# A change to a kernel

A Trainium2 kernel in raw Bass. Each change is traced through the code before it is run; then its result is given, and at the end why.

## The inputs

From the reference program:

~~~python
D_MODEL = 1024
BATCH = 1
SEQ = 512
DEPTH = 1
MIX_WIDTH = D_MODEL
HEAD_DIM = 64
ATT_WIDTH = MIX_WIDTH // 2
ATT_HEADS = ATT_WIDTH // HEAD_DIM
IDX_HEADS = 4
IDX_DIM = HEAD_DIM
TOPK_MAX = 256
Q_BLOCK = 128
ROPE_THETA = 10000.0
INDEXER_SCALE = (IDX_HEADS ** -0.5) * (IDX_DIM ** -0.5)
SSD_WIDTH = MIX_WIDTH - ATT_WIDTH
SSD_HEAD_DIM = 64
SSD_HEADS = SSD_WIDTH // SSD_HEAD_DIM
SSD_GROUPS = 2
D_STATE = 64
CONV_WIDTH = 4
CONV_CH = SSD_WIDTH + 2 * SSD_GROUPS * D_STATE
CHUNK = 128
N_GROUPS_MOE = 4
EXPERTS_PER_GROUP = 4
N_EXPERTS = N_GROUPS_MOE * EXPERTS_PER_GROUP
TOP_K_IN_GROUP = 2
EXPERT_FF = 256
ALPHA = (2 * DEPTH) ** 0.25
BETA = (8 * DEPTH) ** -0.25
LN_EPS = 1e-5
IN_SPLIT_SIZES = (ATT_WIDTH, HEAD_DIM, HEAD_DIM, IDX_HEADS * IDX_DIM, IDX_DIM, IDX_HEADS, SSD_WIDTH, CONV_CH, SSD_HEADS)
IN_WIDTH = sum(IN_SPLIT_SIZES)
IN_SPLIT_POINTS = tuple(int(v) for v in np.cumsum(IN_SPLIT_SIZES)[:-1])
DEPTH_2 = 2
MEM_LEN = 256
RNN_WIDTH = D_MODEL
def setup_inputs(seed=0):
    out = dict(first_inputs(seed))
    for name, value in second_inputs(seed + 1).items():
        if name != "x":
            out[name + "_2"] = value
    return out
def setup_inputs(seed=0):
    import zlib
    import numpy as np
    out = dict(_drawn_inputs(seed))
    spreads = {}
    factors = {'conv_b': 5.777,
     'b_route_group': 18.599,
     'b_route_expert': 8.0,
     'conv_b_2': 6.6,
     'b_rg_2': 200.0,
     'b_ig_2': 64.0,
     'sinks_2': 24.508}
    for name, (base, spread) in spreads.items():
        noise = np.random.default_rng([zlib.crc32(name.encode()), seed]).standard_normal(out[name].shape)
        drawn = base * np.exp(spread * noise) if base else spread * noise
        out[name] = jnp.asarray(drawn.astype(out[name].dtype))
    for name, factor in factors.items():
        out[name] = (out[name] * factor).astype(out[name].dtype)
    return out
~~~

## The kernel

This version passes the check below. Parts that the changes do not touch are left out, as marked.

~~~python
from contextlib import ExitStack
import numpy as np
import concourse.bass as bass
from concourse import mybir
ALU = mybir.AluOpType
ACT = mybir.ActivationFunctionType
F32 = mybir.dt.float32
F32R = mybir.dt.float32r
AX = mybir.AxisListType
P = 128
T = 512
NT = T // P
D = 1024
KD = D // P
HD = 64
# ... lines 16 to 18 left out
A_HEADS, I_HEADS, TOPK = 8, 4, 128
# ... lines 20 to 41 left out
PHASE_SEMS = ("params_landed", "act_link", "dve_link",
# ... lines 43 to 47 left out
              "scores", "scores_read", "maxima", "probs", "sink_exp", "probs_t", "probs_t_copied", "values", "values_read",
# ... lines 49 to 92 left out
def build(nc, A, out):
    KB = 1024
    top = [(nc.sbuf_base + 63) // 64 * 64]
    def place(name, shape, dtype=F32, offset=None):
        size = 4 * int(np.prod(shape[1:]))
        if offset is None:
            offset, top[0] = top[0], (top[0] + size + 63) // 64 * 64
        else:
            offset = arena + offset * KB
        return nc.alloc_sbuf_tensor_at(name, shape, dtype, offset=offset)
# ... lines 103 to 112 left out
    tap_bias = place("tap_bias", [P, KD])
    gate_bias = place("gate_bias", [P, 2, KD])
    lam = place("lam", [P, 8, KD])
    sink = place("sink", [P, Q_HEADS2])
    stats = place("stats", [P, NT, 2, 6])
# ... lines 118 to 127 stand in the diff
    short = place("short", [P, 1])
    sp = place("sp", [P, 8, 32])
    dt_raw = place("dt_raw", [P, 32])
    dt_a = place("dt_a", [P, 32])
    head_in = place("head_in", [P, 4, 8])
# ... lines 133 to 142 left out
    for name, width in CONSTS:
        consts[name] = const[:, at:at + width]
        at += width
    ident = consts["ident"]
    ps = nc.alloc_psum_tensor("ps", [P, 8, 512], F32)
# ... lines 148 to 150 left out
    sc1 = place("sc1", [P, 2, 2, T], F32, 46)
    pt1 = place("pt1", [P, 2, 2, T], F32, 54)
    ot1 = place("ot1", [P, NT, D], F32, 62)
    vt1 = place("vt1", [P, NT, HD], F32, 78)
# ... lines 155 to 178 left out
    sc2 = place("sc2", [P, 2, 2, 256], F32, 26)
    pt2 = place("pt2", [P, 2, 2, 256], F32, 30)
# ... lines 181 to 193 left out
    mt = place("mt", [P, 2, D], F32, 0)
# ... lines 195 to 208 left out
    UNITS1 = [(i, p) for i in range(NT) for p in range(A_HEADS // 2)]
    UNITS2 = [(i, p) for i in range(NT) for p in range(Q_HEADS2 // 2)]
    UNITS3 = [(i, p) for i in range(NT) for p in range(X_HEADS // 2)]
    def width1(unit):
        return (unit[0] + 1) * P
    def width2(unit):
# ... lines 215 to 220 stand in the diff
        s = {name: sem(name) for name in PHASE_SEMS}
        nums = sorted(v.num for v in s.values())
        assert nums == list(range(nums[0], nums[0] + len(nums)))
        phase_range = range(nums[0], nums[-1] + 1)
        raw_landed = [sem(f"raw_landed{i}") for i in range(RING)]
# ... lines 226 to 241 left out
        def f_pair(v, c0, width=256):
            for h in range(2):
                yield v[:, 4 * h:4 * h + 4, c0:c0 + width]
# ... lines 245 to 247 left out
        def slabs_first():
            w = view(A["w_in"][0])
# ... lines 250 to 256 left out
            yield from rows(view(A["w_out"][0]), range(KD))
            yield view(A["w_route"][0])
        def expert_up(e):
            for w in (A["w_gate"], A["w_up"]):
                yield from f_pair(view(w[0][e]), 0)
        def expert_down(e):
            v = view(A["w_down"][0][e])
            for h in range(2):
                yield v[:, :, 512 * h:512 * h + 512]
        def layer_slabs(l):
            w = view(A["w_in_2"][l])
            for c0 in [*range(QQ0, KK0, 256), KK0]:
                yield from f_pair(w, c0)
            for p in range(4):
                yield from f_pair(w, GATT0 + 256 * p)
                yield from f_pair(view(A["w_br_attn_2"][l]), 256 * p)
            for p in range(4):
                yield from f_pair(w, XR0 + 256 * p)
            for name in ("w_rg_2", "w_ig_2"):
                v = A[name][l].rearrange("b (k p) n -> p (b k) n", p=P)
# ... lines 277 to 280 left out
            for p in range(4):
                yield from f_pair(w, GRNN0 + 256 * p)
                yield from f_pair(view(A["w_br_rnn_2"][l]), 256 * p)
            yield from rows(view(A["w_out_2"][l]), range(KD))
            for p in range(4):
                yield from f_pair(view(A["ckv_w_2"][l]), 256 * p)
            yield from rows(view(A["ckv_w_2"][l]), range(KD), D)
            for p in range(4):
                yield from f_pair(view(A["cq_w_2"][l]), 256 * p)
            yield from rows(view(A["co_w_2"][l]), range(KD))
            wi, wo = view(A["ffn_wi_2"][l]), view(A["ffn_wo_2"][l])
# ... lines 292 to 297 left out
        def _(sync):
            slab = Count()
            def load(src):
                slot = slab.n % RING
                if slab.looped or slab.n >= RING:
                    sync.wait_ge(lo_done, slab.at(1 - RING))
                    if slab.looped:
                        sync.sem_inc(loads_begun, 1)
                k, n = src.shape[1], src.shape[2]
                sync.dma_start(w_raw[:, slot, :k * n].rearrange("p (k n) -> p k n", k=k), src)\
                    .then_inc(raw_landed[slot], 16)
                slab.n += 1
            for src in [*slabs_first(), *expert_up(0)]:
                load(src)
            assert slab.n == N_FIRST + 4
            with sync.Fori(0, EXPERTS - 1) as e:
                slab.enter(e * N_EXPERT)
                for src in [*expert_up(e + 1), *expert_down(e)]:
                    load(src)
            slab.leave()
            slab.n += (EXPERTS - 2) * N_EXPERT
            for src in expert_down(EXPERTS - 1):
                load(src)
            assert slab.n == L_BASE
            with sync.Fori(0, LAYERS) as l:
                slab.enter(l * N_LAYER)
                for src in layer_slabs(l):
                    load(src)
# ... lines 326 to 330 left out
        def _(pool):
            def low(slot, value):
                pool.wait_ge(hi_done, value)
                pool.tensor_tensor(w_lo[:, slot, :], w_raw[:, slot, :], w_hi[:, slot, :].bitcast(F32),
                                   ALU.subtract).then_inc(lo_done, 1)
# ... lines 336 to 341 left out
        def _(pe):
            slab, phase = Count(), Count()
            used_later = [False]
            def mm(o, a, b, first=True, last=True, inc=None):
                ins = pe.matmul(o, a, b, start=first, stop=last)
                if inc is not None:
                    assert not used_later[0]
                    ins.then_inc(s[inc], 1)
                elif used_later[0]:
                    ins.then_inc(slab_used, 1)
                    used_later[0] = False
                return ins
            def flip(o, a, inc=None):
                n = a.shape[0]
                ins = pe.transpose(o, a, ident[:n, :n])
                if inc is not None:
                    assert not used_later[0]
                    ins.then_inc(s[inc], 1)
                elif used_later[0]:
                    ins.then_inc(slab_used, 1)
                    used_later[0] = False
# ... lines 363 to 376 left out
            def three(o, ah, al, bh, bl, first, last, inc=None):
                mm(o, ah, bh, first, False)
                mm(o, al, bh, False, False)
                return mm(o, ah, bl, False, last, inc)
            def three_t(o, xh, xl, wh, wl, first, last, inc=None):
                mm(o, xh, wh, first, False)
                mm(o, xh, wl, False, False)
                return mm(o, xl, wh, False, last, inc)
            def pair_f(banks, xh, xl, width=256, nt=T, inc="products"):
                for h in range(2):
                    slot = take()
                    for c, m in enumerate((P, width - P)):
                        for kk in range(4):
                            k, col, end = 4 * h + kk, kk * width + c * P, kk == 3
# ... lines 391 to 408 left out
            def narrow_t(bank, width, step, inc):
                slot = take()
                for t in range(NT):
                    for k in range(KD):
                        tk, wk = slice(t * P, t * P + P), slice(k * width, k * width + width)
                        three_t(ps[:, bank, t * step:t * step + width], x_hi[:, k, tk], x_lo[:, k, tk],
# ... lines 415 to 417 left out
            def to_features(src, tiles=NT):
                for k in range(KD):
                    for t in range(tiles):
                        flip(ps[:, k, t * P:t * P + P], src[:, t, k * P:k * P + P],
                             "transposed" if t == tiles - 1 else None)
            def normed_to_features():
                flush()
                pe.wait_ge(s["summed"], NT)
                for t in range(NT):
                    pe.wait_ge(s["normalised"], t + 1)
# ... lines 428 to 459 stand in the diff
            for p in range(4):
                pair_f((2 * p, 2 * p + 1), x_hi, x_lo, 196 if p == 3 else 256)
            barrier()
            for j, c in enumerate((0, 1, 2, 3, 5, 6)):
                mm(ps[:, j, :], consts["rot1"], pf[:, c, :], inc="products")
            mm(ps[:, 6, :], consts["dup"], pf[:, 4, :], inc="products")
            mm(ps[:, 7, :], consts["duprot"], pf[:, 4, :], inc="products")
            pe.wait_ge(s["banks_read"], 1)
            mm(ps[:, 0, :], consts["dup"][:68, :], pf[:68, 7, :], inc="products")
            pe.wait_ge(s["banks_read"], 2)
            mm(ps[:, 1, :], consts["duprot"][:68, :], pf[:68, 7, :], inc="products")
            pe.wait_ge(s["banks_read"], 3)
            for t in range(NT):
                flip(ps[:, 2, t * P:t * P + P], pf[:, 4, t * P:t * P + P], "products" if t == NT - 1 else None)
            pe.wait_ge(s["banks_read"], 4)
            for t in range(NT):
                flip(ps[:, 3, t * P:t * P + 68], pf[:68, 7, t * P:t * P + P], "products" if t == NT - 1 else None)
            barrier()
            for i in range(1, NT):
                for h in range(I_HEADS):
# ... lines 480 to 482 left out
                    mm(ps[:, h, 0:(i + 1) * P], pf[b:b + HD, 5 + h // 2, i * P:i * P + P],
                       pf[b:b + HD, 7, 0:(i + 1) * P], inc="scores")
# ... lines 485 to 498 left out
            used_later[0] = True
            barrier()
            def scores1(u, unit):
                i, p = unit
                for h in range(2):
# ... lines 504 to 510 stand in the diff
                for t in range(NT):
                    flip(ps[:, c, t * P:t * P + P], xc1[:, c, t * P:t * P + P], "transposed" if t == NT - 1 else None)
            pe.wait_ge(s["sp_done"], 1)
            mm(ps[:, 5, 0:32], consts["tri"], dt_a[:, :])
            mm(ps[:, 6, 0:32], consts["one"], dt_a[:, :], inc="cumulated")
            barrier()
            for c in range(NT):
                tk = slice(c * P, c * P + P)
                for g in range(S_GROUPS):
# ... lines 520 to 523 left out
                    mm(ps[:, g, 0:P], xc1[r, 4, tk], xc1[r, 5, tk])
                    for h in range(4):
                        col = c * 8 + g * 4 + h
                        mm(ps[:, 2 + g, h * P:h * P + P], dt_a[:, col:col + 1].broadcast_to([P, P]), consts["tri"],
# ... lines 528 to 530 left out
                for g in range(S_GROUPS):
                    r = slice(HD * g, HD * g + HD)
                    mm(ps[:, 5 + 2 * g, 0:256], xc1[r, 5, tk], prev[r, :])
                    mm(ps[r, 6, 0:256], bt1[:, c, g * HD:g * HD + HD], xdec[:, c, g * 256:g * 256 + 256])
                for g in range(S_GROUPS):
                    pe.wait_ge(s["decayed"], 2 * c + g + 1)
                    for h in range(4):
                        q = (g * 4 + h) * HD
                        mm(ps[:, 4, q:q + HD], lm[:, g, h, :], xdt[:, c, q:q + HD],
                           inc="chunk_products" if (h == 3 and g == 1) else None)
            barrier()
            to_features(ot1)
# ... lines 543 to 579 left out
            with pe.Fori(0, LAYERS) as l:
# ... lines 581 to 589 left out
                for c in range(8):
                    mm(ps[:, c, :], consts["rot2"], qf[:, c, :], inc="products")
                pe.wait_ge(s["banks_read"], 1)
                mm(ps[:, 0, :], consts["rot2"], kr[:, :], inc="products")
                pe.wait_ge(s["banks_read"], 2)
                for t in range(NT):
                    flip(ps[:, 1, t * P:t * P + P], vr[:, t * P:t * P + P], "products" if t == NT - 1 else None)
                pe.wait_ge(s["turned"], 9)
                mm(ps[:, 2, :], consts["swap"], ks[:, 0, :], inc="products")
                barrier()
                def scores2(u, unit):
                    i, p = unit
                    lo, w = max(i - 1, 0) * P, width2(unit)
                    for h in range(2):
                        b = HD * h
                        mm(ps[:, 2 * (u % 2) + h, 0:w], qf[b:b + HD, p, i * P:i * P + P],
                           ks[b:b + HD, 0 if p // 4 == h else 1, lo:lo + w], inc="scores" if h == 1 else None)
                def values2(unit, h, j):
                    kv = HD * (unit[1] // 4)
                    return vt2[:, max(unit[0] - 1, 0) + j, kv:kv + HD]
                attention(UNITS2, width2, sc2, pt2, scores2, values2)
# ... lines 611 to 641 left out
                for p in range(4):
                    pair_f((2 * p, 2 * p + 1), x_hi, x_lo)
                barrier()
                gated(yh, yl)
                barrier()
# ... lines 647 to 653 stand in the diff
                    pair_f((2 * p, 2 * p + 1), mem_h, mem_l, nt=MEM)
                pe.wait_ge(s["evacuated"], 4)
                rows_t(mem_h, mem_l, KD, tiles=2)
                barrier()
                for p in range(4):
                    pair_f((2 * p, 2 * p + 1), x_hi, x_lo)
                barrier()
                def scores3(u, unit):
                    i, p = unit
                    for h in range(2):
                        for k in range(2):
                            c = 2 * (2 * p + h) + k
                            mm(ps[:, 2 * (u % 2) + h, 0:MEM], qc[:, c, i * P:i * P + P], kc[:, c, :],
                               k == 0, k == 1, "scores" if (h == 1 and k == 1) else None)
                def values3(unit, h, j):
                    head = 2 * unit[1] + h
                    return vc[:, j, 256 * head:256 * head + 256]
                attention(UNITS3, width3, sc3, pt3, scores3, values3)
# ... lines 672 to 693 left out
        def _(act):
            slab, phase = Count(), Count()
            links = [0]
            def link(ins):
                links[0] += 1
                ins.then_inc(s["act_link"], 1)
                act.wait_ge(s["act_link"], links[0])
# ... lines 701 to 706 left out
            def split(count, end=None):
                for _ in range(count):
# ... lines 709 to 714 left out
                    act.activation(w_hi[:, n % RING, :], w_raw[:, n % RING, :], ACT.Copy).then_inc(hi_done, 1)
                    slab.n += 1
            def load(*pairs):
                for dst, src in pairs:
                    act.dma_start(dst, src).then_inc(s["params_landed"], 16)
            def high_parts(hi, nt=T, affine=None):
                for k in range(KD):
                    act.wait_ge(s["transposed"], k + 1)
                    if affine is None:
                        act.activation(hi[:, k, 0:nt], ps[:, k, 0:nt], ACT.Copy).then_inc(s["hi_ready"], 1)
                        continue
                    g, b = affine(k)
                    if k >= 2:
# ... lines 728 to 755 stand in the diff
                act.wait_ge(s["sp_sum"], 1)
                act.activation(log, u, ACT.Ln).then_inc(s["sp_log"], 1)
            def per_feature(name, l):
                return A[name + "_f"][l]
            def load_norm(g, b, l):
                load((gain[:, 0, :], A[g][l].partition_broadcast(P)), (gain[:, 1, :], A[b][l].partition_broadcast(P)),
# ... lines 762 to 768 left out
            act.dma_start(const[:, :], A["tables"]).then_inc(start, 16)
            act.dma_start(res[:, :, :], A["x"][0].rearrange("(t p) d -> p t d", p=P)).then_inc(start, 16)
# ... lines 771 to 774 left out
            for j in range(8):
                m = 68 if j == 7 else P
                act.wait_ge(s["products"], j + 1)
                act.activation(pf[:m, j, :], ps[:m, j, :], ACT.Copy).then_inc(s["evacuated"], 1)
# ... lines 779 to 783 left out
            act.activation(vt1[:, :, :], tv[:, :, HD:2 * HD], ACT.Copy)
            act.wait_ge(s["products"], 12)
            tw = ps[:, 3, :].rearrange("p (t n) -> p t n", t=NT)
            act.activation(iw[:, :, :], tw[:, :, 64:68], ACT.Copy, scale=IDX_SCALE)
            barrier()
            for i in range(1, NT):
                w = (i + 1) * P
                for h in range(I_HEADS):
                    act.wait_ge(s["scores"], 4 * (i - 1) + h + 1)
# ... lines 793 to 795 left out
            for j in range(6):
                act.wait_ge(s["products"], j + 1)
                act.activation(pf[:, 8 + j, :], ps[:, j, :], ACT.Copy).then_inc(s["evacuated"], 1)
# ... lines 799 to 801 left out
            act.activation(dt_raw[:, :], ps[:, 6, 0:32], ACT.Copy)
# ... lines 803 to 805 left out
                act.activation(zt[:, t, :], ps[:, t, :], ACT.Silu)
            barrier()
            load((taps[:, :, 0:6], per_feature("conv_w", 0)),
                 (tap_bias[:, 0:6], per_feature("conv_b", 0)),
                 (head_in[:, 0, :], A["dt_bias"][0].partition_broadcast(P)),
# ... lines 811 to 817 stand in the diff
            for c in range(6):
                act.activation(xc1[:, c, :], pf[:, 8 + c, :], ACT.Identity, scale=taps[:, 3, c:c + 1],
                               bias=tap_bias[:, c:c + 1]).then_inc(s["taps0"], 1)
            act.activation(head_in[:, 3, :], head_in[:, 1, :], ACT.Exp).then_inc(s["gate_exp"], 1)
            softplus(sp[:, 2, :], sp[:, 1, :], sp[:, 4, :], sp[:, 3, :])
# ... lines 823 to 825 left out
            for c in range(4):
                act.wait_ge(s["transposed"], c + 1)
                act.activation(xt1[:, :, c * P:c * P + P], ps[:, c, :].rearrange("p (t n) -> p t n", t=NT),
                               ACT.Copy).then_inc(s["tokens_x"], 1)
            act.wait_ge(s["transposed"], 5)
            act.activation(bt1[:, :, :], ps[:, 4, :].rearrange("p (t n) -> p t n", t=NT), ACT.Copy)
            act.wait_ge(s["decay_in"], 1)
            act.activation(dec[:, 4, :], dec[:, 0, :], ACT.Exp).then_inc(s["decays"], 1)
            act.activation(dec[:, 5, :], dec[:, 3, :], ACT.Exp).then_inc(s["decays"], 1)
            act.activation(dec_t[:, :], dec[:, 2, :], ACT.Exp).then_inc(s["decays"], 1)
            barrier()
            for j in range(2 * NT):
                act.wait_ge(s["decay_masked"], j + 1)
                for h in range(4):
                    col = (j // 2) * 8 + (j % 2) * 4 + h
                    act.activation(lm[:, j % 2, h, :], lm[:, j % 2, h, :], ACT.Exp, bias=dec[:, 1, col:col + 1])\
# ... lines 842 to 848 left out
            load((route_b[:, :], A["b_route"][0].partition_broadcast(P)))
            split(7)
            deviations()
            act.wait_ge(s["params_landed"], 16 * 5)
# ... lines 853 to 855 left out
            act.activation(rt[:, :, 0:20], ps[:, 7, 0:P].rearrange("p (t n) -> p t n", t=NT)[:, :, 0:20], ACT.Copy)\
# ... lines 857 to 859 left out
            act.activation(rt[:, :, 24:28], rt[:, :, 24:28], ACT.Exp).then_inc(s["gate_exp"], 1)
            act.wait_ge(s["gate_in"], 2)
            act.activation(rt[:, :, 52:53], rt[:, :, 52:53], ACT.Exp).then_inc(s["gate_exp"], 1)
            def expert(e, after):
# ... lines 864 to 867 left out
                for c in range(2):
                    act.wait_ge(s["hidden"], 2 * e + (c + 1))
                    act.activation(eh[:, c, :], ehd[:, c, :], ACT.Copy).then_inc(s["hidden_hi"], 1)
# ... lines 871 to 881 left out
            act.wait_ge(s["params_landed"], 16 * 4)
            barrier()
            with act.Fori(0, LAYERS) as l:
                slab.enter(l * N_LAYER, l * (N_LAYER // RING))
                end = slab.n + N_LAYER
                load((taps[:, :, :], per_feature("conv_w_2", l)),
# ... lines 888 to 891 left out
                     (sink[:, :], A["sinks_2"][l].partition_broadcast(P)))
                split(RING)
                high_parts(x_hi)
                act.wait_ge(s["params_landed"], 16 * 6)
                barrier()
                for j in range(10):
                    act.wait_ge(s["products"], j + 1)
                    dst = qf[:, j, :] if j < 8 else (kr[:, :] if j == 8 else vr[:, :])
                    act.activation(dst, ps[:, j % 8, :], ACT.Copy).then_inc(s["evacuated"], 1)
                    if j % 2:
                        split(2)
                barrier()
                softplus(lam[:, 2, :], lam[:, 1, :], lam[:, 4, :], lam[:, 3, :])
                act.wait_ge(s["products"], 10)
                act.activation(vt2[:, :, :], ps[:, 1, :].rearrange("p (t n) -> p t n", t=NT), ACT.Copy)
# ... lines 907 to 913 stand in the diff
                def gates_of(p):
                    b = 4 * (p % 2)
                    for c in range(2):
                        act.wait_ge(s["products"], 4 * p + c + 1)
                        if p >= 1:
# ... lines 919 to 925 left out
                for j in range(8):
# ... lines 927 to 929 left out
                    link(act.activation(t4[:, j % 4, :], ps[:, j, :], ACT.Copy))
                    act.activation(xc2[:, j, :], t4[:, j % 4, :], ACT.Identity, scale=taps[:, 3, j:j + 1],
                                   bias=tap_bias[:, j:j + 1]).then_inc(s["taps0"], 1)
                    if j % 2:
                        split(2)
                        for i in ((j - 3, j - 2) if j >= 3 else ()):
                            act.wait_ge(s["convolved"], i + 1)
                            act.activation(yh[:, i, :], xc2[:, i, :], ACT.Copy).then_inc(s["hi_ready"], 1)
                for i in (6, 7):
                    act.wait_ge(s["convolved"], i + 1)
                    act.activation(yh[:, i, :], xc2[:, i, :], ACT.Copy).then_inc(s["hi_ready"], 1)
                barrier()
                for j in range(8):
                    act.wait_ge(s["products"], j + 1)
                    act.activation(ga[:, j, :], ps[:, j, :], ACT.Sigmoid, bias=gate_bias[:, 0, j:j + 1])\
# ... lines 945 to 947 left out
                for j in range(8):
# ... lines 949 to 951 left out
                    act.activation(vbuf[:, j % 2, :], ps[:, j, :], ACT.Sigmoid, bias=gate_bias[:, 1, j:j + 1])\
# ... lines 953 to 955 left out
                for j in range(8):
                    act.activation(t8[:, j, :], ga[:, j, :], ACT.Tanh, scale=lam[:, 6, j:j + 1])\
                       .then_inc(s["tanh_done"], 1)
                for j in range(8):
                    act.activation(ga[:, j, :], ga[:, j, :], ACT.Exp, scale=lam[:, 7, j:j + 1])\
# ... lines 961 to 965 left out
                for j in range(8):
# ... lines 967 to 970 left out
                    if j % 2:
                        split(2)
                        for i in (j - 1, j):
                            act.wait_ge(s["chunk_ready"], i + 1)
                            act.activation(yh[:, i, :], xc2[:, i, :], ACT.Copy).then_inc(s["hi_ready"], 1)
                barrier()
                for p in range(4):
                    gates_of(p)
                    for j in (2 * p, 2 * p + 1):
                        act.wait_ge(s["chunk_ready"], j + 1)
                        act.activation(mh[:, j, :], mg[:, j, :], ACT.Copy).then_inc(s["hi_ready"], 1)
# ... lines 982 to 993 stand in the diff
                    act.wait_ge(s["products"], j + 1)
                    act.activation(kc[:, j, :], ps[:, j, 0:MEM], ACT.Copy).then_inc(s["evacuated"], 1)
                    if j % 2:
                        split(2)
                split(8)
                for t in range(2):
                    act.wait_ge(s["products"], 8 + t + 1)
                    act.activation(vc[:, t, :].rearrange("p (h n) -> p h n", h=2), ps[:, 2 * t:2 * t + 2, :], ACT.Copy)
                barrier()
                for j in range(8):
                    act.wait_ge(s["products"], j + 1)
                    act.activation(qc[:, j, :], ps[:, j, :], ACT.Copy)
# ... lines 1006 to 1008 left out
                attention(UNITS3, width3, sc3, pt3)
# ... lines 1010 to 1015 left out
                act.wait_ge(s["params_landed"], 16 * 4)
                norm_high_parts()
                barrier()
                for half, (c0, n) in enumerate(FF_HALVES):
                    for p in range(n // 2):
# ... lines 1021 to 1027 left out
                        for c in range(2):
                            act.wait_ge(s["hidden"], 2 * p + c + 1)
                            act.activation(fh[:, 2 * p + c, :], fhd[:, c, :], ACT.Copy).then_inc(s["hidden_hi"], 1)
# ... lines 1031 to 1035 left out
                act.wait_ge(s["params_landed"], 16 * 4)
# ... lines 1037 to 1039 left out
        def _(dve):
            phase = Count()
            links = [0]
            def link(ins):
                links[0] += 1
                ins.then_inc(s["dve_link"], 1)
                dve.wait_ge(s["dve_link"], links[0])
# ... lines 1047 to 1055 left out
            def low_parts(hi, lo, source, nt=T, count=KD):
                for k in range(count):
                    dve.wait_ge(s["hi_ready"], k + 1)
                    dve.tensor_tensor(lo[:, k, 0:nt], source(k), hi[:, k, 0:nt].bitcast(F32), ALU.subtract)\
                       .then_inc(s["lo_ready"], 1)
            def from_banks(nt=T):
                return lambda k: ps[:, k, 0:nt]
            def from_vbuf(k):
                return vbuf[:, k % 2, :]
            def heads(v, n):
# ... lines 1066 to 1087 stand in the diff
                        dve.tensor_scalar(dst, src, scale, None, ALU.mult).then_inc(s["scores_read"], 1)
                    else:
                        dve.scalar_tensor_tensor(dst, src, scale, mask.unsqueeze(1).broadcast_to([P, 2, w]),
# ... lines 1091 to 1104 stand in the diff
                dve.tensor_tensor(mag, mag, x, ALU.max).then_inc(s["sp_in"], 1)
            def softplus_end(x, e, u, log, tmp, to):
                dve.wait_ge(s["sp_exp"], 1)
                dve.tensor_scalar(u, e, 1.0, None, ALU.add).then_inc(s["sp_sum"], 1)
                dve.wait_ge(s["sp_sum"], 1)
                link(dve.tensor_scalar(tmp, u, -1.0, None, ALU.add))
                link(dve.tensor_tensor(tmp, e, tmp, ALU.subtract))
                link(dve.reciprocal(to, u))
                link(dve.tensor_tensor(tmp, tmp, to, ALU.mult))
                dve.wait_ge(s["sp_log"], 1)
                link(dve.tensor_tensor(tmp, tmp, log, ALU.add))
                link(dve.tensor_scalar(to, x, 0.0, None, ALU.max))
                link(dve.tensor_tensor(to, to, tmp, ALU.add))
            def layer_norm(alpha, in_banks=True):
                def first(t):
                    if in_banks:
                        dve.wait_ge(s["products"], t + 1)
                        y = res[:, t, :].rearrange("p (a b) -> p a b", a=2)
                        dve.scalar_tensor_tensor(y, y, alpha, ps[:, 2 * t:2 * t + 2, :], ALU.mult, ALU.add)\
# ... lines 1124 to 1128 left out
                    dve.tensor_scalar(mv[:, t, 1:2], mv[:, t, 1:2], EPS, None, ALU.add).then_inc(s["variance"], 1)
                def second(t):
                    dve.wait_ge(s["deviation"], t + 1)
                    link(dve.reciprocal(rdev[:, t:t + 1], dev[:, t:t + 1]))
                    dve.tensor_scalar(res[:, t, :], res[:, t, :], mv[:, t, 0:1], rdev[:, t:t + 1],
                                      ALU.subtract, ALU.mult).then_inc(s["normalised"], 1)
# ... lines 1135 to 1139 left out
            def residual_gain(scale=None):
# ... lines 1141 to 1143 left out
                for t in range(NT):
                    ins = dve.tensor_tensor(res[:, t, :], res[:, t, :], gain[:, 1, :], ALU.add)
                link(ins)
                if scale is not None:
                    link(dve.tensor_scalar(res[:, :, :], res[:, :, :], scale, None, ALU.mult))
# ... lines 1149 to 1152 left out
            for j, c in enumerate((0, 1, 2, 3, 5, 6)):
# ... lines 1154 to 1157 left out
                link(dve.tensor_tensor(pf[:, c, :], rl[:, 0, :], rl[:, 1, :], ALU.add))
            for c, plain, turned, ready in ((4, 6, 7, 11), (7, 0, 1, 12)):
# ... lines 1160 to 1162 left out
                link(dve.tensor_tensor(pf[:, c, :], rl[:, 0, :], rl[:, 1, :], ALU.add))
            barrier()
            link(dve.memset(ones[:, :], 1.0))
            for i in range(1, NT):
                w = (i + 1) * P
                for h in range(I_HEADS):
# ... lines 1169 to 1173 left out
                    else:
                        dve.scalar_tensor_tensor(ix[:, i - 1, 0:w], rl[:, h, 0:w], iw[:, i, h:h + 1],
                                                 ix[:, i - 1, 0:w], ALU.mult, ALU.add).then_inc(s["relu_used"], 1)
                    dve.wait_ge(s["relu_used"], n)
                link(dve.tensor_tensor(ix[:, i - 1, w - P:w], ix[:, i - 1, w - P:w], consts["cmask"], ALU.add))
            link(dve.tensor_copy(mb[:, 0, 0:P], consts["cmask"]))
            for i in range(1, NT):
                w = (i + 1) * P
                sc, work, eq, pre = ix[:, i - 1, 0:w], ix[:, 3, 0:w], rl[:, 0, 0:w], rl[:, 1, 0:w]
                for r in range(TOPK // 8):
                    link(dve.max(top8[:, :], sc if r == 0 else work))
                    if r < TOPK // 8 - 1:
                        link(dve.match_replace(work, top8[:, :], sc if r == 0 else work, GONE))
                least = top8[:, 7:8]
                link(dve.tensor_scalar(mb[:, i, 0:w], sc, least, None, ALU.is_gt))
                link(dve.tensor_reduce(short[:, :], mb[:, i, 0:w], AX.X, ALU.add))
                link(dve.tensor_scalar(short[:, :], short[:, :], -1.0, float(TOPK), ALU.mult, ALU.add))
                link(dve.tensor_scalar(eq, sc, least, None, ALU.is_equal))
                link(dve.tensor_tensor_scan(pre, ones[:, 0:w], eq, 0.0, ALU.mult, ALU.add))
                link(dve.scalar_tensor_tensor(eq, pre, short[:, 0:1], eq, ALU.is_le, ALU.mult))
                link(dve.tensor_tensor(mb[:, i, 0:w], mb[:, i, 0:w], eq, ALU.add))
# ... lines 1195 to 1201 stand in the diff
                                   head_in[:, 0:1, :].broadcast_to([P, NT, 8]), ALU.add))
            softplus_start(x_sp, mag)
            for c in range(6):
                dve.wait_ge(s["taps0"], c + 1)
                for back in (1, 2, 3):
                    ins = dve.scalar_tensor_tensor(xc1[:, c, back:T], pf[:, 8 + c, 0:T - back], taps[:, 3 - back, c:c + 1],
                                                   xc1[:, c, back:T], ALU.mult, ALU.add)
# ... lines 1209 to 1220 left out
            dve.tensor_tensor(dec[:, 3, :], dec[:, 2, :], dec[:, 0, :], ALU.subtract).then_inc(s["decay_in"], 1)
            dve.wait_ge(s["tokens_x"], 4)
            x3, xdt3, xdec3 = (v[:, :, :].rearrange("p t (h n) -> p (t h) n", n=HD) for v in (xt1, xdt, xdec))
            link(dve.tensor_tensor(xdt3, x3, wide(dt, HD), ALU.mult))
            for t in range(NT):
                dve.tensor_tensor(heads(xsk[:, t, :], 8), heads(xt1[:, t, :], 8), wide(head_in[:, 2, :], HD), ALU.mult)
            dve.wait_ge(s["decays"], 3)
            dve.tensor_tensor(xdec3, xdt3, wide(dec[:, 5, :], HD), ALU.mult)
# ... lines 1229 to 1234 left out
            for c in range(NT):
                for g in range(S_GROUPS):
# ... lines 1237 to 1240 left out
                    dve.tensor_tensor(lm[:, g, :, :], heads(ps[:, 2 + g, :], 4),
                                      consts["cmask_t"].unsqueeze(1).broadcast_to([P, 4, P]), ALU.add)\
# ... lines 1243 to 1250 left out
                for g in range(S_GROUPS):
                    ins = dve.tensor_tensor(heads(yt[:, 256 * g:256 * g + 256], 4), heads(ps[:, 5 + 2 * g, 0:256], 4),
                                            wide(dec[:, 4, 8 * c + 4 * g:8 * c + 4 * g + 4], HD), ALU.mult)
                link(ins)
                link(dve.tensor_tensor(yt[:, :], yt[:, :], ps[:, 4, :], ALU.add))
                link(dve.tensor_tensor(heads(prev[:, :], 4), heads(prev[:, :], 4), wide(dec4[:, c, :], HD), ALU.mult))
                dve.tensor_tensor(prev[:, :], prev[:, :], ps[:, 6, 0:256], ALU.add).then_inc(s["state_ready"], 1)
                dve.wait_ge(s["state_ready"], c + 1)
                link(dve.tensor_tensor(yt[:, :], yt[:, :], xsk[:, c, :], ALU.add))
                link(dve.tensor_tensor(ot1[:, c, 512:D], yt[:, :], zt[:, c, :], ALU.mult))
                link(dve.scalar_tensor_tensor(sq[:, :], ot1[:, c, 512:D], 1.0, ot1[:, c, 512:D], ALU.mult, ALU.mult,
                                              accum_out=mv[:, c, 0:1]))
            dve.tensor_scalar(mv[:, :, 0], mv[:, :, 0], 1.0 / 512, EPS, ALU.mult, ALU.add).then_inc(s["variance"], 1)
            dve.wait_ge(s["deviation"], 1)
            link(dve.reciprocal(rdev[:, :], dev[:, :]))
            for c in range(NT):
                dve.tensor_scalar(ot1[:, c, 512:D], ot1[:, c, 512:D], rdev[:, c:c + 1], None, ALU.mult)
# ... lines 1268 to 1275 left out
            link(dve.tensor_tensor(rt[:, :, 0:20], rt[:, :, 0:20],
                                   route_b[:, :].unsqueeze(1).broadcast_to([P, NT, 20]), ALU.add))
            one4 = lambda v, n: v.broadcast_to([P, NT, n])
            def first_of_best(logits, best, onehot):
                link(dve.tensor_reduce(best, logits, AX.X, ALU.max))
                link(dve.tensor_tensor(onehot, logits, one4(best, 4), ALU.is_equal))
                link(dve.tensor_tensor(onehot, onehot, rank, ALU.mult))
                link(dve.tensor_reduce(rt[:, :, 63:64], onehot, AX.X, ALU.max))
# ... lines 1284 to 1289 left out
            dve.tensor_tensor(g_exp, g_log, one4(g_max, 4), ALU.subtract).then_inc(s["gate_in"], 1)
            e_log, e_tmp = rt[:, :, 32:36], rt[:, :, 36:40]
            link(dve.tensor_tensor(e_log, rt[:, :, 4:8], one4(rt[:, :, 28:29], 4), ALU.mult))
            for g in range(1, GROUPS):
                link(dve.tensor_tensor(e_tmp, rt[:, :, 4 + 4 * g:8 + 4 * g], one4(rt[:, :, 28 + g:29 + g], 4), ALU.mult))
                link(dve.tensor_tensor(e_log, e_log, e_tmp, ALU.add))
# ... lines 1296 to 1298 left out
            link(dve.tensor_tensor(e_tmp, e_tmp, e_log, ALU.add))
            first_of_best(e_tmp, m2, hot2)
            dve.tensor_tensor(e12, m2, m1, ALU.subtract).then_inc(s["gate_in"], 1)
            dve.wait_ge(s["gate_exp"], 2)
            gsum, w1, w2 = rt[:, :, 53:54], rt[:, :, 54:55], rt[:, :, 55:56]
            link(dve.tensor_reduce(gsum, g_exp, AX.X, ALU.add))
            link(dve.tensor_scalar(w1, e12, 1.0, None, ALU.add))
# ... lines 1306 to 1337 left out
            dve.wait_ge(s["params_landed"], 16 * 4)
# ... lines 1339 to 1341 left out
            with dve.Fori(0, LAYERS) as l:
# ... lines 1343 to 1350 left out
                for j in range(9):
                    raw, dst = (qf[:, j, :], qf[:, j, :]) if j < 8 else (kr[:, :], ks[:, 0, :])
# ... lines 1353 to 1357 left out
                    dve.tensor_tensor(dst, vbuf[:, 0, :], vbuf[:, 1, :], ALU.add).then_inc(s["turned"], 1)
# ... lines 1359 to 1412 left out
                for p in range(4):
                    b = 4 * (p % 2)
                    for c in range(2):
# ... lines 1416 to 1421 left out
                        dve.tensor_tensor(mg[:, j, :], mg[:, j, :], vbuf[:, c, :], ALU.add).then_inc(s["chunk_ready"], 1)
# ... lines 1423 to 1473 left out
                dve.wait_ge(s["params_landed"], 16 * 4)
# ... lines 1475 to 1504 left out
~~~

## The check

Each version is built for the chip and then run in the instruction-level simulator with its race detector on. The run must end, and the outputs must be finite and agree with the reference within bounds. A version can fail by a data race, a semaphore race, a deadlock, NaN or inf, wrong values, a read of memory that it has not written, or a refusal by the build. The simulator fills memory that was never written with NaN and refuses most reads of bytes that still belong to an earlier tile. The race detector takes semaphore waits and drains, with what follows from them, as order. Queue order serves between TensorE's matmuls and transposes, except in the row-tile case below; on another engine it does not order a compute instruction's write after an earlier compute instruction's read, whatever the distance. It also counts as data races, when nothing orders them, two engines on one PSUM bank and 32-partition quadrant, reads included; two matmuls from different row tiles of one tiling mode into one bank and quadrant; and two Pool instructions in which different Q7 cores both read or both write the same 16 partitions, the cores being counted from each operand's start partition. A wait on an engine's compute instruction covers its earlier compute instructions. Most reads of SBUF or PSUM bytes last written under another tensor's name are refused, padding included.

## Change 1, to the kernel above

~~~diff
--- before.py
+++ after.py
@@ -118,10 +118,10 @@
     mv = place("mv", [P, NT, 2])
     dev = place("dev", [P, NT])
     rdev = place("rdev", [P, NT])
-    nmax = place("nmax", [P, 2, 2])
-    den = place("den", [P, 2, 2])
-    esink = place("esink", [P, 2, 2])
-    rden = place("rden", [P, 2, 2])
+    nmax = place("nmax", [P, 4, 2])
+    den = place("den", [P, 4, 2])
+    esink = place("esink", [P, 4, 2])
+    rden = place("rden", [P, 4, 2])
     vbuf = place("vbuf", [P, 2, T])
     iw = place("iw", [P, NT, I_HEADS])
     top8 = place("top8", [P, 8])
@@ -215,6 +215,10 @@
         return 2 * P if unit[0] else P
     def width3(unit):
         return MEM
+    def transposed_bank(u, h, by_head):
+        return ps[:, 4 + (2 * u + h) % 3, :] if by_head else ps[:, 4 + u % 2, 256 * h:256 * h + 256]
+    def values_bank(u, by_head):
+        return ps[:, 7, 256 * (u % 2):256 * (u % 2) + 256] if by_head else ps[:, 6 + u % 2, :]
     with ExitStack() as ctx:
         def sem(name):
             return ctx.enter_context(nc.semaphore(name))
@@ -428,32 +432,45 @@
                     for k in range(KD):
                         flip(ps[:, k, t * P:t * P + P], res[:, t, k * P:k * P + P],
                              "transposed" if t == NT - 1 else None)
-            def attention(units, width, sc, pt, scores_of, values_of):
+            def attention(units, width, sc, pt, scores_of, values_of, by_head=False):
+                last = len(units) - 1
                 def scores(u):
+                    if u > last:
+                        return
                     if u >= 2:
                         pe.wait_ge(s["scores_read"], u - 1)
                     scores_of(u, units[u])
-                scores(0)
-                for u, unit in enumerate(units):
-                    n = width(unit) // P
-                    if u + 1 < len(units):
-                        scores(u + 1)
+                def transposes(u):
+                    n = width(units[u]) // P
                     pe.wait_ge(s["probs"], 2 * u + 2)
-                    if u >= 1:
-                        pe.wait_ge(s["probs_t_copied"], u)
                     for h in range(2):
+                        item = 2 * u + h if by_head else u
+                        if by_head and item >= 3:
+                            pe.wait_ge(s["probs_t_copied"], item - 2)
+                        if not by_head and h == 0 and item >= 2:
+                            pe.wait_ge(s["probs_t_copied"], item - 1)
                         for j in range(n):
-                            flip(ps[:, 4 + h, j * P:j * P + P], sc[:, u % 2, h, j * P:j * P + P],
-                                 "probs_t" if (h == 1 and j == n - 1) else None)
-                    pe.wait_ge(s["probs_t_copied"], u + 1)
+                            flip(transposed_bank(u, h, by_head)[:, j * P:j * P + P], sc[:, u % 2, h, j * P:j * P + P],
+                                 "probs_t" if (j == n - 1 and (by_head or h == 1)) else None)
+                def values(u):
+                    n = width(units[u]) // P
+                    pe.wait_ge(s["probs_t_copied"], 2 * (u + 1) if by_head else u + 1)
                     if u >= 2:
                         pe.wait_ge(s["values_read"], u - 1)
                     for h in range(2):
                         for j in range(n):
-                            v = values_of(unit, h, j)
+                            v = values_of(units[u], h, j)
                             dv = v.shape[-1]
-                            mm(ps[:, 6 + u % 2, h * dv:h * dv + dv], pt[:, u % 2, h, j * P:j * P + P], v,
+                            mm(values_bank(u, by_head)[:, h * dv:h * dv + dv], pt[:, u % 2, h, j * P:j * P + P], v,
                                j == 0, j == n - 1, "values" if (h == 1 and j == n - 1) else None)
+                scores(0)
+                scores(1)
+                for u in range(last + 1):
+                    transposes(u)
+                    scores(u + 2)
+                    if u >= 1:
+                        values(u - 1)
+                values(last)
             pe.wait_ge(start, 16 * 2)
             to_features(res)
             barrier()
@@ -504,7 +521,7 @@
                     b = HD * h
                     mm(ps[:, 2 * (u % 2) + h, 0:width1(unit)], pf[b:b + HD, p, i * P:i * P + P],
                        pf[b:b + HD, 4, 0:width1(unit)], inc="scores" if h == 1 else None)
-            attention(UNITS1, width1, sc1, pt1, scores1, lambda unit, h, j: vt1[:, j, :])
+            attention(UNITS1, width1, sc1, pt1, scores1, lambda unit, h, j: vt1[:, j, :], by_head=True)
             barrier()
             for c in range(5):
                 pe.wait_ge(s["activated"], c + 1)
@@ -647,7 +664,6 @@
                 rows_t(mh, ml, KD)
                 normed_to_features()
                 barrier()
-                pe.wait_ge(s["params_landed"], 16)
                 to_features(mt, tiles=2)
                 barrier()
                 for p in range(4):
@@ -728,28 +744,35 @@
                         act.wait_ge(s["lo_ready"], k - 1)
                     link(act.activation(vbuf[:, k % 2, 0:nt], ps[:, k, 0:nt], ACT.Identity, scale=g, bias=b))
                     act.activation(hi[:, k, 0:nt], vbuf[:, k % 2, 0:nt], ACT.Copy).then_inc(s["hi_ready"], 1)
-            def attention(units, width, sc, pt, sink_of=None):
+            def attention(units, width, sc, pt, sinks=False, by_head=False):
                 def exps(u):
                     w = width(units[u])
                     act.wait_ge(s["maxima"], u + 1)
+                    if u >= 4:
+                        act.wait_ge(s["values_read"], u - 3)
                     for h in range(2):
                         act.activation(sc[:, u % 2, h, 0:w], sc[:, u % 2, h, 0:w], ACT.Exp,
-                                       bias=nmax[:, u % 2, h:h + 1], accum_out=den[:, u % 2, h:h + 1])\
+                                       bias=nmax[:, u % 4, h:h + 1], accum_out=den[:, u % 4, h:h + 1])\
                            .then_inc(s["probs"], 1)
-                    if sink_of:
-                        for h in range(2):
-                            q = sink_of(units[u], h)
-                            act.activation(esink[:, u % 2, h:h + 1], sink[:, q:q + 1], ACT.Exp,
-                                           bias=nmax[:, u % 2, h:h + 1]).then_inc(s["sink_exp"], 1)
+                    if sinks:
+                        act.activation(esink[:, u % 4, :], esink[:, u % 4, :], ACT.Exp).then_inc(s["sink_exp"], 1)
                 exps(0)
                 for u, unit in enumerate(units):
                     if u + 1 < len(units):
                         exps(u + 1)
                     w = width(unit)
-                    act.wait_ge(s["probs_t"], u + 1)
                     if u >= 2:
                         act.wait_ge(s["values"], u - 1)
-                    act.activation(pt[:, u % 2, :, 0:w], ps[:, 4:6, 0:w], ACT.Copy).then_inc(s["probs_t_copied"], 1)
+                    if by_head:
+                        for h in range(2):
+                            act.wait_ge(s["probs_t"], 2 * u + h + 1)
+                            act.activation(pt[:, u % 2, h, 0:w], transposed_bank(u, h, True)[:, 0:w], ACT.Copy)\
+                               .then_inc(s["probs_t_copied"], 1)
+                    else:
+                        act.wait_ge(s["probs_t"], u + 1)
+                        src = ps[:, 4 + u % 2, :].rearrange("p (h n) -> p h n", h=2)
+                        act.activation(pt[:, u % 2, :, 0:w], src[:, :, 0:w], ACT.Copy)\
+                           .then_inc(s["probs_t_copied"], 1)
             def softplus(e, x, log, u):
                 act.wait_ge(s["sp_in"], 1)
                 act.activation(e, x, ACT.Exp, scale=-1.0).then_inc(s["sp_exp"], 1)
@@ -811,7 +834,7 @@
                  (head_in[:, 1, :], A["a_log"][0].partition_broadcast(P)),
                  (head_in[:, 2, :], A["d_skip"][0].partition_broadcast(P)),
                  (norm_w[:, :], per_feature("ssd_norm_w", 0)))
-            attention(UNITS1, width1, sc1, pt1)
+            attention(UNITS1, width1, sc1, pt1, by_head=True)
             act.wait_ge(s["params_landed"], 16 * 6)
             split(1)
             barrier()
@@ -907,7 +930,7 @@
                 act.wait_ge(s["products"], 11)
                 act.activation(ks[:, 1, :], ps[:, 2, :], ACT.Copy)
                 barrier()
-                attention(UNITS2, width2, sc2, pt2, lambda unit, h: 2 * unit[1] + h)
+                attention(UNITS2, width2, sc2, pt2, sinks=True)
                 barrier()
                 high_parts(oh2)
                 barrier()
@@ -982,12 +1005,12 @@
                     split(2)
                 barrier()
                 load_norm("ln1_g_2", "ln1_b_2", l)
+                load((mt[:, :, :], A["mem_2"][0].rearrange("(t p) d -> p t d", p=P)))
                 split(8)
                 deviations()
-                act.wait_ge(s["params_landed"], 16 * 4)
+                act.wait_ge(s["params_landed"], 16 * 5)
                 norm_high_parts()
                 barrier()
-                load((mt[:, :, :], A["mem_2"][0].rearrange("(t p) d -> p t d", p=P)))
                 high_parts(mem_h, nt=MEM)
                 barrier()
                 for j in range(8):
@@ -1066,22 +1089,13 @@
                 return v.rearrange("p (h n) -> p h n", h=n)
             def wide(v, n):
                 return v.unsqueeze(2).broadcast_to([v.shape[0], v.shape[1], n])
-            def attention(units, width, sc, mask_of, scale, out_of, sinks=None):
-                def finish(u):
-                    dst = out_of(units[u])
-                    dv = dst.shape[2]
-                    dve.wait_ge(s["values"], u + 1)
-                    if sinks:
-                        dve.wait_ge(s["sink_exp"], 2 * u + 2)
-                        link(dve.tensor_tensor(den[:, u % 2, :], den[:, u % 2, :], esink[:, u % 2, :], ALU.add))
-                    link(dve.reciprocal(rden[:, u % 2, :], den[:, u % 2, :]))
-                    dve.tensor_tensor(dst, heads(ps[:, 6 + u % 2, 0:2 * dv], 2), wide(rden[:, u % 2, :], dv), ALU.mult)\
-                       .then_inc(s["values_read"], 1)
-                for u, unit in enumerate(units):
-                    w = width(unit)
+            def attention(units, width, sc, mask_of, scale, out_of, sinks=None, by_head=False):
+                def front(u):
+                    unit = units[u]
+                    w, high = width(unit), nmax[:, u % 4, :]
                     dve.wait_ge(s["scores"], u + 1)
                     if u >= 2:
-                        dve.wait_ge(s["probs_t"], u - 1)
+                        dve.wait_ge(s["probs_t"], 2 * (u - 1) if by_head else u - 1)
                     dst, src = sc[:, u % 2, :, 0:w], ps[:, 2 * (u % 2):2 * (u % 2) + 2, 0:w]
                     mask = mask_of(unit)
                     if mask is None:
@@ -1091,14 +1105,27 @@
                                                  ALU.mult, ALU.add).then_inc(s["scores_read"], 1)
                     dve.wait_ge(s["scores_read"], u + 1)
                     if sinks:
-                        link(dve.tensor_reduce(nmax[:, u % 2, :], dst, AX.X, ALU.max))
-                        link(dve.tensor_tensor(nmax[:, u % 2, :], nmax[:, u % 2, :], sinks(unit), ALU.max))
-                        dve.tensor_scalar(nmax[:, u % 2, :], nmax[:, u % 2, :], -1.0, None, ALU.mult)\
-                           .then_inc(s["maxima"], 1)
+                        link(dve.tensor_reduce(high, dst, AX.X, ALU.max))
+                        link(dve.tensor_tensor(high, high, sinks(unit), ALU.max))
+                        dve.tensor_tensor(esink[:, u % 4, :], sinks(unit), high, ALU.subtract)
+                        dve.tensor_scalar(high, high, -1.0, None, ALU.mult).then_inc(s["maxima"], 1)
                     else:
-                        dve.tensor_reduce(nmax[:, u % 2, :], dst, AX.X, ALU.max, negate=True).then_inc(s["maxima"], 1)
-                    if u >= 1:
-                        finish(u - 1)
+                        dve.tensor_reduce(high, dst, AX.X, ALU.max, negate=True).then_inc(s["maxima"], 1)
+                def finish(u):
+                    dst, total = out_of(units[u]), den[:, u % 4, :]
+                    dv = dst.shape[2]
+                    dve.wait_ge(s["values"], u + 1)
+                    if sinks:
+                        dve.wait_ge(s["sink_exp"], u + 1)
+                        link(dve.tensor_tensor(total, total, esink[:, u % 4, :], ALU.add))
+                    link(dve.reciprocal(rden[:, u % 4, :], total))
+                    dve.tensor_tensor(dst, heads(values_bank(u, by_head)[:, 0:2 * dv], 2),
+                                      wide(rden[:, u % 4, :], dv), ALU.mult).then_inc(s["values_read"], 1)
+                for u in range(len(units)):
+                    front(u)
+                    if u >= 2:
+                        finish(u - 2)
+                finish(len(units) - 2)
                 finish(len(units) - 1)
             def softplus_start(x, mag):
                 link(dve.tensor_scalar(mag, x, -1.0, None, ALU.mult))
@@ -1195,7 +1222,7 @@
                 link(dve.tensor_scalar(mb[:, i, 0:w], mb[:, i, 0:w], -1.0, -NEG, ALU.add, ALU.mult))
             barrier()
             attention(UNITS1, width1, sc1, lambda unit: mb[:, unit[0], 0:width1(unit)], HD ** -0.5,
-                      lambda unit: heads(ot1[:, unit[0], P * unit[1]:P * unit[1] + P], 2))
+                      lambda unit: heads(ot1[:, unit[0], P * unit[1]:P * unit[1] + P], 2), by_head=True)
             barrier()
             x_sp, mag, e_sp, u_sp, l_sp, tmp, dt = (sp[:, i, :] for i in range(7))
             link(dve.tensor_tensor(x_sp.rearrange("p (t h) -> p t h", t=NT), dt_raw[:, :].rearrange("p (t h) -> p t h", t=NT),
~~~

### Trace

1. Hunks in order.
- Hunk 1: `nmax`, `den`, `esink`, `rden` grow to `[P, 4, 2]`; slot index becomes `u % 4`.
- Hunk 2: `transposed_bank` gives bank `4 + (2u+h) % 3` by head, else half `h` of bank `4 + u % 2`. `values_bank` gives half `u % 2` of bank 7 by head, else bank `6 + u % 2`.
- Hunk 3: TensorE `attention` becomes `scores(0)`, `scores(1)`, then per u `transposes(u)`, `scores(u+2)`, `values(u-1)`, and finally `values(last)`. It uses `scores_read`, `probs`, `probs_t`, `probs_t_copied`, `values`, `values_read`.
- Hunk 4: the first TensorE attention gets `by_head=True`.
- Hunk 5: `pe.wait_ge(s["params_landed"], 16)` before `to_features(mt, tiles=2)` goes.
- Hunk 6: ScalarE `exps` gains a `values_read` wait, uses 4 slots and one in-place Exp on `esink` (`sink_exp` +1 per unit); the `pt` copies are per head or per bank.
- Hunks 7, 8: ScalarE call sites get `by_head=True` and `sinks=True`.
- Hunk 9: the `mt` load moves one phase earlier; the wait becomes `16 * 5`.
- Hunks 10, 11: VectorE splits into `front` and `finish`, with `finish` two units behind; a new `tensor_tensor` writes `esink`.
- Hunk 12: the first VectorE attention gets `by_head=True`.

2. Shapes. By head, a transpose is at most 4 × 128 = 512 columns, one bank. Values are 2 × 64 = 128 columns in a 256-column half. Otherwise widths are at most 256 per head (`width2` gives 128 or 256, `src` has 256 columns per head). The third attention's values are 2 × 256 = 512, one bank. The growth of hunk 1 is 4 × 16 bytes per partition. All operands are legal: each VectorE instruction takes at most one PSUM tensor, and ScalarE may read PSUM.

3. First attention, transposed banks. There are 4 × 4 = 16 units and 32 items. Items 0 to 5 take banks 4, 5, 6, 4, 5, 6. Item 3 reuses bank 4 after `pe.wait_ge(s["probs_t_copied"], item - 2)` = 1, the copy of item 0. Item 17 (bank 6) waits for 15, the copy of item 14 (bank 6). Item 31 (bank 5) waits for 29, the copy of item 28 (bank 5). ScalarE copies item `2u+h` after `probs_t >= 2u+h+1`, the last flip of that item; the Trainium skill, "TensorE: Matmul & The Clock Gate", states that matmuls start and end in program order, so the last flip covers the others. The three-bank ring holds.

4. First attention, bank 7. Does TensorE write bank 7 while VectorE reads it? Writes: `mm(values_bank(u, by_head)[:, h * dv:h * dv + dv], ...)`, all 128 partitions. Reads: `dve.tensor_tensor(dst, heads(values_bank(u, by_head)[:, 0:2 * dv], 2), ...)` in `finish`, which increments `values_read`.
- `values(0)` writes columns 0:128 and takes `values` to 1.
- `finish(0)` waits `values >= 1` and reads columns 0:128.
- `values(1)` writes columns 256:384. Its `values_read` wait is under `if u >= 2`, so it has none. It waits `probs_t_copied >= 4`.

Before the change, units 0 and 1 used banks 6 and 7; now both use bank 7. The Trainium skill, "PSUM — Partial Sum Buffer", states that a different address in the same bank and quadrant still collides, and the check counts such a pair as a data race.

5. Is `values(1)` after `finish(0)` by some chain? TensorE order: S0, S1, T0, S2, T1, S3, V0, T2, S4, V1. VectorE order: front0, front1, front2, finish0, front3, finish1. The waits ahead of V1:
- T2 needs `probs >= 6`, that is exps(2), which needs `maxima >= 3`, front2. This lies before finish0.
- S4 needs `scores_read >= 3`, front2 again.
- V1 needs `probs_t_copied >= 4`, the copies of unit 1. ScalarE order is e0, e1, c0, e2, c1, e3, so c1 follows e2, which reaches only front2. The `values_read` wait in `exps` begins at u = 4.

No wait reaches finish0 or front3, so V1 is not ordered after finish0.

6. Is `finish(0)` after `values(1)`? finish0 waits `values >= 1`, V0 only. front2 ahead of it waits `scores >= 3` (S2) and `probs_t >= 2` (T0), both before V1. Neither direction is ordered: a TensorE write and a VectorE read on bank 7, all four quadrants.

7. Middle and last trips. `values(8)` waits `values_read >= 7`, finish6, but not finish7. T9 and S11 reach front9, and finish7 follows front9 on VectorE. `values(15)` waits for 14, finish13; T15 reaches front15, and `finish(14)` comes after front15. The unordered pair V(u) against finish(u-1) recurs on every unit from 1 to 15.

8. Deadlock before that point? S0, S1 → front0, front1 → e0, e1 → T0 → c0. S2 needs `scores_read >= 1`; front2 needs S2 and T0. T1 item 3 needs copy count 1, given by c0. e2 needs front2; V0 needs count 2. All are met, so execution reaches V1 and finish0. Later, e4 needs finish0, which needs V0: no cycle.

9. Other slots in this attention. front(u) rewrites `sc` slot `u % 2` after `probs_t >= 2(u-1)`, the transposes of u-2, which followed exps(u-2). That also covers the readers of `nmax` slot `u % 4`. `den` slot `u % 4` is rewritten after `values_read >= u-3`, finish(u-4). `pt` slot `u % 2` is rewritten after `values >= u-1`. `rden` slot reuse: finish(u) writes it after finish(u-4) read it, and the `link` waits in finish(u-3) cover that earlier VectorE read.

10. Second and third attention banks. T(u) reuses bank `4 + u % 2` after `probs_t_copied >= u-1`, the copy of u-2. V(u) reuses bank `6 + u % 2` after finish(u-2). Neighbouring units sit on different banks, so these are clear of each other. `sink_exp >= u+1` matches one increment per unit.

11. Sinks branch. `dve.tensor_tensor(esink[:, u % 4, :], sinks(unit), high, ALU.subtract)` reads `high` and carries no `link`. The next instruction, `dve.tensor_scalar(high, high, -1.0, None, ALU.mult)`, writes `high`. By the check, queue order on VectorE does not order a write after an earlier read. This is a second unordered pair, in the second attention inside the layer loop. The value, exp(sink − max), equals the old one, and `maxima` covers the `esink` write for ScalarE.

12. `mt` load. ScalarE waits `16 * 5` and then a `barrier()`, which orders the TensorE reads. The passing `16 * 4` implies four loads in `load_norm`, whose tail is left out; five DMAs give 80. `mt` lies at arena offset 0, 8 KiB. The placement lines that say which tensors share those bytes in the earlier phase are left out.

13. Weighing. The first attention runs before the layer loop. Steps 4 to 7 show an unordered TensorE write and VectorE read of bank 7, starting with `values(1)` against `finish(0)`; the lack of order holds on every schedule. The read and write of `high` in step 11 come later and are unordered too. No refusal or deadlock precedes them in the printed lines. The forecast is a data race, a PSUM bank conflict on bank 7.

Verdict before the run: it fails with a data race (chance of passing: 3 in 100).

### Result

The version failed with a data race.

~~~text
PsumBankConflict: PSUM bank conflict (core 0): PE WRITE(ps) and the earlier DVE READ(ps) both use PSUM bank 7, partitions 0-31, and nothing orders them: the earlier instruction is DVE instruction #174 and engine PE is only synchronized with DVE instructions through #172.
Prior Instruction I-11784 : DVE TensorTensor wait:S[dve_link]>=1 out=[dt.float32@ot1_91_set:[[4096, 128], [1, 128]]] in=[dt.float32@ps_set+3584:[[4096, 128], [1, 128]], dt.float32@rden_70_set:[[8, 128], [1, 2], [0, 64]]] op=AluOpType.mult  update:S[values_read]++1
Current Instruction I-2378 :  PE Matmult wait:S[probs_t_copied]>=4 out=[dt.float32@ps_set+3840:[[4096, 128], [1, 64]]] in=[dt.float32@vt1_92_set:[[256, 128], [1, 64]], dt.float32@pt1_90_set+1024:[[2048, 128], [1, 128]]] start_tensor_calc=True stop_tensor_calc=True tile_size=(128, 128) tile_position=(0, 0) 
~~~

## Trying a fix

Steps 4 and 5 found it: DVE #174, at ps+3584, is `finish(0)`; I-2378, at ps+3840 after `probs_t_copied` 4, is `values(1)`. By head, `values(u)` must wait for `values_read` u, not u - 1. Step 11's unlinked `esink` subtraction gets `link` too.

~~~diff
--- before.py
+++ after.py
@@ -456,6 +456,7 @@
                     n = width(units[u]) // P
                     pe.wait_ge(s["probs_t_copied"], 2 * (u + 1) if by_head else u + 1)
-                    if u >= 2:
-                        pe.wait_ge(s["values_read"], u - 1)
+                    behind = 0 if by_head else 1
+                    if u > behind:
+                        pe.wait_ge(s["values_read"], u - behind)
                     for h in range(2):
                         for j in range(n):
@@ -1108,5 +1109,5 @@
                         link(dve.tensor_reduce(high, dst, AX.X, ALU.max))
                         link(dve.tensor_tensor(high, high, sinks(unit), ALU.max))
-                        dve.tensor_tensor(esink[:, u % 4, :], sinks(unit), high, ALU.subtract)
+                        link(dve.tensor_tensor(esink[:, u % 4, :], sinks(unit), high, ALU.subtract))
                         dve.tensor_scalar(high, high, -1.0, None, ALU.mult).then_inc(s["maxima"], 1)
                     else:
~~~

By head, `values(u)` now follows `finish(u - 1)`, which needs only `values(u - 1)` and `front(u + 1)`; `scores(u + 1)` and `transposes(u - 1)` are already ahead on TensorE, so no cycle forms, the last unit included. The other attentions keep their count. The added link orders the read of `high` before its overwrite. The chief risk left is the earlier `mt` load at arena offset 0, whose neighbours are not printed. Chance of passing: 77 in 100.

The patched version passed the check.

The run confirms that the reported conflict is gone; the patched version was not run on a chip. The wait cures it and keeps the shared bank 7, giving up the overlap of `values(u)` with `finish(u - 1)`. "must wait" is too strong: separate banks would serve too. The `link` answers step 11 by the check's printed rule. "needs only" fails at u = 15: there is no `front(16)`, and `finish(14)` follows `front(15)`.

## Why change 1 failed

The rule comes from the check: two engines on one bank and quadrant need an order, whatever the columns. The Trainium skill, "PSUM — Partial Sum Buffer", gives `PSUM_COLLISION` on trn2 for an overlap in time, with mostly wrong data for the reader, so a chip can give wrong numbers there (not run). Before the change, bank `6 + u % 2` kept neighbouring units apart, and the wait on unit u − 2 covered the reuse.

The trace in hindsight. Steps 4 to 6 decided it, naming the reported pair and the chain that stops at `front(2)`.

That nothing orders the pair of step 11 follows from the check's rule that queue order on VectorE does not order a write after an earlier read. Neither run shown here reported it: the first run stopped at bank 7 before the layer loop, and the patched version already has the `link`. What a chip does with the unlinked lines was not run.

Step 2, "4 × 16 bytes per partition", counts the tensors' own sizes. The space taken does not grow: `place` rounds each tensor to 64 bytes, so 16 → 32 bytes adds 0.

Step 12 rested on left-out lines; the patched version keeps the moved `mt` load and `16 * 5` and passed, which settles it for the check.

To carry over. When a change packs two slots of a PSUM ring into halves of one bank, check that the TensorE write of unit u is ordered against the other engine's read of unit u − 1: a wait on unit u − 2 protects the columns, not the bank.
